# A change to a kernel

A Trainium2 kernel in raw Bass. Each change is traced through the code before it is run; then its result is given, and at the end why.

## The inputs

From the reference program:

~~~python
D_MODEL = 2048
BATCH = 1
SEQ = 256
DEPTH = 1
GRID_W = 64
CTX_LEN = 256
D_MIX = D_MODEL
D_ATTN = D_MIX // 2
D_RWKV = D_MIX - D_ATTN
HEAD_DIM = 64
N_HEADS_A = D_ATTN // HEAD_DIM
N_KV_HEADS = 4
GQA_GROUP = N_HEADS_A // N_KV_HEADS
WINDOW = 128
BLOCK = 128
BAND = BLOCK + 2 * WINDOW
ROPE_BASE = 10000.0
RWKV_HEAD = 64
N_HEADS_R = D_RWKV // RWKV_HEAD
D_DECAY_LORA = max(32, int(round(1.8 * D_RWKV ** 0.5 / 32)) * 32)
D_AAA_LORA = max(32, int(round(1.8 * D_RWKV ** 0.5 / 32)) * 32)
D_GATE_LORA = max(32, int(round(0.6 * D_RWKV ** 0.8 / 32)) * 32)
D_FF = -(-(8 * D_MODEL) // (3 * 256)) * 256
NORM_EPS = 1e-6
LNX_EPS = 64e-5
MASK_VALUE = -1e30
ATTN_SPLITS = (D_ATTN, N_KV_HEADS * HEAD_DIM, N_KV_HEADS * HEAD_DIM)
RWKV_SPLITS = (D_RWKV, D_RWKV, D_RWKV, D_DECAY_LORA, D_DECAY_LORA, D_AAA_LORA, D_AAA_LORA, D_GATE_LORA)
D_IN_ATTN = sum(ATTN_SPLITS)
D_IN_RWKV = sum(RWKV_SPLITS)
D_IN = D_IN_ATTN + D_IN_RWKV
F32 = jnp.float32
DEPTH_2 = 2
def setup_inputs(seed=0):
    out = dict(first_inputs(seed))
    for name, value in second_inputs(seed + 1).items():
        if name != "x":
            out[name + "_2"] = value
    return out
def setup_inputs(seed=0):
    import zlib
    import numpy as np
    out = dict(_drawn_inputs(seed))
    spreads = {}
    factors = {'attn_sink': 8.0,
     'k_a': 4.019,
     'lnx_g': 7.203,
     'lnx_b': 8.0,
     'norm_b_2': 8.0,
     'mem_norm_g_2': 8.0,
     'kv_norm_g_2': 8.0,
     'final_norm_g_2': 2.727}
    for name, (base, spread) in spreads.items():
        noise = np.random.default_rng([zlib.crc32(name.encode()), seed]).standard_normal(out[name].shape)
        drawn = base * np.exp(spread * noise) if base else spread * noise
        out[name] = jnp.asarray(drawn.astype(out[name].dtype))
    for name, factor in factors.items():
        out[name] = (out[name] * factor).astype(out[name].dtype)
    return out
~~~

## The kernel

This version passes the check below. Parts that the changes do not touch are left out, as marked.

~~~python
import itertools
from collections import Counter
from contextlib import ExitStack
import numpy as np
import concourse.bass as bass
from concourse import mybir
F32 = mybir.dt.float32
F32R = mybir.dt.float32r
ALU = mybir.AluOpType
ACT = mybir.ActivationFunctionType
AX = mybir.AxisListType
MUL, ADD, SUB, MAX = ALU.mult, ALU.add, ALU.subtract, ALU.max
T = 256
NRAW = 6
NW = 4
AHEAD = 3
# ... lines 17 to 38 left out
        self.j, self.name, self.nt, self.kg, self.w, self.kind, self.n, self.a = j, name, nt, kg, w, kind, n, a
# ... lines 40 to 46 left out
EARLY = (4, 5, 0, 1, 2)
def weight_stream():
# ... lines 49 to 55 left out
    for kg, before in enumerate(BESIDE_NORM):
# ... lines 57 to 95 left out
    for j, (name, nt, kg) in enumerate(names):
        kind = {"ada": "raw", "adaT": "raw", "w_gd": "tail"}.get(name, "split")
        out.append(Tile(j, name, nt, kg, 160 if name == "w_gd" else 256, kind, n, a))
        n, a = n + (kind != "raw"), a + (kind == "raw")
# ... lines 100 to 108 stand in the diff
        for g in list(live):
            for _ in range(g[1]):
                if next(g[0], "end") == "end":
                    live.remove(g)
                    break
# ... lines 114 to 121 left out
def rest(g):
    for _ in g:
        pass
# ... lines 125 to 130 left out
def limited(g, n):
    for _ in range(n):
        if next(g, "end") == "end":
            return
        yield
def chain(*gens):
    for g in gens:
        yield from g
# ... lines 139 to 153 left out
        self.key, self.banks, self.wide, self.n = key, banks, wide, None
# ... lines 155 to 157 left out
class Program:
# ... lines 159 to 161 left out
        self.A, self.io, self.out, self.sems, self.table = mem.__getitem__, io, out, sems, table
        self.e, self.live = (e, True) if e is not None else (Silent(), False)
        self.seen, self.count, self.i, self.split, self.gate, self.g = {}, Counter(), 0, 0, GATE, 0
        self.fences, self.used, self.ropes, self.turns, self.gated = 0, {}, 0, [], None
        self.ps = self.A("ps")
        self.names()
    def sig(self, name, key, by=1):
        self.count[name] += by
        if self.live:
            assert self.table[name, key] == self.count[name], (name, key)
        else:
            assert (name, key) not in self.table, (name, key)
            self.table[name, key] = self.count[name]
        return self.sems[name]
    def wait_ge(self, name, key):
        if not self.live:
            return
        v = self.table[name, key]
        if v > self.seen.get(name, 0):
            self.seen[name] = v
            self.e.wait_ge(self.sems[name], v)
# ... lines 183 to 187 left out
    def fence(self):
        self.fences += 1
        if self.end_sem:
            self.e.drain().then_inc(self.sig(self.end_sem, self.fences), 1)
        return self.fences
    def wait_fence(self, f):
        for name in ("end_mm", "end_s", "end_v", "end_g"):
            if name != self.end_sem:
                self.wait_ge(name, f)
    def bank(self, b, name, key):
        pass
    def X(self, b):
        return self.ps[:, 4 + b, :]
# ... lines 201 to 204 left out
    def cst(self, name, n):
        o = COLS[name]
        return self.cs[:, o:o + n]
    def names(self):
        A = self.A
        self.cs = A("const")
        self.ident, self.ones, self.blk = self.cst("ident", 128), self.cst("ones", 128), self.cst("blk", 128)
# ... lines 212 to 215 left out
        self.acts = {"HA": (A("hah"), A("hal")), "HB": (A("hbh"), A("hbl"))}
# ... lines 217 to 225 left out
        self.vT = A("vT")
# ... lines 227 to 232 left out
        self.kT, self.qT, self.rT = A("xk"), A("hb_q"), A("hb_r")
# ... lines 234 to 241 left out
        self.yT = self.mix[:, 8:16, :]
# ... lines 243 to 260 left out
        self.wide = [A("ob")[:, i, :] for i in range(2)]
# ... lines 262 to 271 left out
    def schedule(self):
# ... lines 273 to 284 left out
        both = [(fb, 0, "B", 128 * fb, "both", 0) for fb in range(2)]
        xonly = self.xonly
# ... lines 287 to 301 left out
        rest(limited(dense, 1))
        attention = self.attn()
        run_all((limited(dense, 12), 1), (limited(attention, 12), 1))
        run_all((dense, 1), (limited(attention, 20), 1), (self.key_norms(), 1))
        self.rwkv_lora()
        scales = self.key_scales()
        run_all((attention, 1), (limited(scales, 6), 3))
        self.rwkv_load()
# ... lines 310 to 316 stand in the diff
        self.reload_x()
        for n, g in enumerate(outs):
            if n == 5:
                self.silu(1)
            rest(g)
        self.root_of_sums(3)
        for part, (k0, k1) in enumerate(((0, 4), (4, 8), (8, 11))):
            for j in range(2 * k0, 2 * k1):
                gate = self.gemm("ffn1", j, range(4), self.halved("B", "HA"), "v", lambda g, j=j: self.glu_gate(g, j))
# ... lines 326 to 349 left out
    xonly = [(0, 256 * fb, "B", 128 * fb, "HA", 0) for fb in range(2)]
# ... lines 351 to 354 left out
        for _ in g:
# ... lines 356 to 358 left out
        before = None
# ... lines 360 to 393 left out
    def split_ahead(self, i=None):
        for j in range(self.split, min((self.i if i is None else i) + AHEAD + 1, self.gate)):
            if TILES[j].kind != "raw":
                self.split_tile(TILES[j])
            elif TILES[j].name == "adaT":
                self.ada_rows(TILES[j])
            self.split = j + 1
# ... lines 401 to 415 left out
        at = T * (R % 2) if R >= 10 else 0
# ... lines 417 to 427 left out
    def gemm(self, name, nt, kgs, outs, frees, ev, w=256, kbase=0):
        nb = 1 + max(o[0] for o in outs)
        pool = 2 if self.ada_active else 4
        self.g = -(-self.g // nb) * nb
        job = Job((name, nt, kbase), [(self.g + b) % pool for b in range(nb)], outs[0][2][0] == "W")
        self.g += nb
        for b, at in enumerate(job.banks):
            self.bank(at, "ev_" + frees[0], (job.key, b if frees[1:] else 0))
        begun = set()
        kgs = list(kgs)
        for at, kg in enumerate(kgs):
# ... lines 439 to 445 stand in the diff
        ev(job)
    def products(self, t, job, outs, w, kg, begun, final):
        pass
    ada_active = False
    def halved(self, kind, acts):
        return [(i, 0, "WB", 128 * i, acts, 0) if kind == "B" else (i, 0, "WA", 0, acts, i) for i in range(2)]
    def low(self, job):
        return self.ps[:, job.banks[0]:job.banks[0] + 2, T:2 * T]
# ... lines 454 to 460 left out
    def dense(self):
# ... lines 462 to 475 left out
        outs = [(0, 256 * fb, "B", 32 * fb, "HA", 0) for fb in range(2)]
        yield from self.gemm("w_gd", 0, range(4), outs, "v", self.ev_gd, w=160)
        self.ada_active = False
    def nothing(self, *a):
        pass
    def no_steps(self, *a):
        return iter(())
    spills_done = begin = modulation = token_shift_gains = root_of_sums = nothing
    ev_shift2 = ev_kA = ev_vA = ev_q = rotate_q = ev_r = ev_gd = ev_mem = ev_x = glu_gate = swiglu = nothing
    reload_x = reload_x2 = begin_retention = begin_dilated = end = nothing
    normed = attn = no_steps
    def norm_in_place(self, which, r):
# ... lines 488 to 495 stand in the diff
        f, b = (64 * (ck - first) for ck in self.chunks(n))
        return slice(f, f + 64), slice(b + 63, b - 1 if b else None, -1)
    def prepare(self, n):
        self.pre_lw(n, self.take())
        yield
        self.pre_ab(n, self.take())
        yield
        self.pre_decay(n, self.take())
        yield
        self.pre_kd(n)
        yield
        self.pre_kh(n)
        yield
        self.pre_v(n, self.take())
        yield
        self.pre_k(n, self.take())
        yield
        self.pre_b(n, self.take())
        yield
        self.pre_bt(n, self.take())
        yield
        self.pre_x(n, self.take())
        yield
        self.pre_ak(n, self.take())
        yield
        if n >= 4:
            self.pre_btr(n, self.take())
            yield
            self.pre_akr(n, self.take())
            yield
# ... lines 526 to 529 left out
    def advance(self, n):
        k = self.take()
        self.adv_av(n, k)
        yield
        self.adv_r(n, k)
        yield
        self.adv_u(n, self.take())
        yield
        if n >= 4:
            k = self.take()
            self.adv_yz(n, k)
            yield
            self.adv_y(n, k)
            yield
# ... lines 544 to 551 stand in the diff
        yield
        if next(pre, "end") != "end":
            yield
        for _ in range(2):
            if next(pre, "end") != "end":
                yield
            if next(adv, "end") != "end":
                yield
        for _ in adv:
            yield
            if next(pre, "end") != "end":
                yield
        yield from pre
    def invert(self, n):
        for s in range(2):
            self.inv_xt(n, 0, s)
            yield
        for lv in range(1, 6):
            for s in range(2):
                self.inv_t1(n, lv, s)
                yield
            for s in range(2):
                self.inv_x(n, lv, s)
                yield
            for s in range(2):
                self.inv_xt(n, lv, s)
                yield
# ... lines 579 to 582 left out
    def bonus(self):
        self.bonus_begin()
        yield
        for c in range(8):
            self.bonus_a(c, self.take())
            yield
            self.bonus_k(c)
            yield
            self.bonus_v(c, self.take())
            yield
    def even(self, v, lv):
        return v.rearrange("... (b t n) -> ... b t n", t=2, n=2 ** lv)[..., 0, :]
    def odd(self, v, lv):
        return v.rearrange("... (b t n) -> ... b t n", t=2, n=2 ** lv)[..., 1, :]
    def rwkv(self):
# ... lines 598 to 627 stand in the diff
    def tile(self, name, nt, kind, acts, finish):
        m = self.m2
        self.m2 += 1
        return m, self.then_rotate(self.gemm(name, nt, range(4), self.halved(kind, acts), "v2" if finish[:3] == "rot" else "v",
                                             lambda j: self.finish(finish, j, m)))
    def then_rotate(self, g):
        for i, _ in enumerate(g):
# ... lines 635 to 666 left out
        for tiles, after in groups:
# ... lines 668 to 677 left out
        before = None
        for tiles, after in groups:
# ... lines 680 to 695 left out
                        self.tile(wname, q0 + h, "B", "HA", "plain"), self.tile(wname, q0 + 4 + h, "B", "HA", "gated")]
# ... lines 697 to 740 left out
    def project(self, name, which, r, heads, beside):
        outs = [(0, 256 * fb, "B", 128 * fb, "wide", 0) for fb in range(2)]
# ... lines 743 to 745 left out
        mixed = (self.mix_done(name, k) for k in EARLY)
        for _ in range(2):
# ... lines 748 to 767 left out
class Tensor(Program):
    end_sem = "end_mm"
# ... lines 770 to 772 left out
    def bank(self, b, name, key):
        if b in self.leaves:
            self.wait_ge(*self.leaves[b])
        self.leaves[b] = (name, key)
# ... lines 777 to 808 left out
        for fb in range(2):
# ... lines 810 to 812 left out
    def products(self, t, job, outs, w, kg, begun, final):
        hi, lo = (v.rearrange("p (c n) -> p c n", c=4) for v in self.hi_lo(t))
        self.wait_ge("hi", t.n)
        self.wait_ge("lo_g" if t.n % 2 else "lo_v", t.n)
        for kc in range(4):
            for n, (bi, off, kind, c0, acts, tb) in enumerate(outs):
# ... lines 819 to 824 stand in the diff
                    ah, al = (v[:, :, k, :] for v in self.context_and_x)
                else:
                    self.wait_ge(*self.ready[acts, k])
                    ah, al = (v[:, k, :] for v in self.acts[acts])
                if kc == 0 and not begun and job.key in PACED:
                    self.e.matmul(self.G(job.banks[bi])[:, 0:256], self.ident, self.cst("ident", 256), start=True, stop=True, skip_group_check=True)
                if kind[0] == "W":
# ... lines 832 to 835 left out
                    else:
                        r = slice(128 * tb, 128 * tb + 128)
                        both = self.A("whl")[:, :, t.n % NW, 256 * kc:256 * kc + 256]
# ... lines 839 to 862 left out
        for fb in range(2):
# ... lines 864 to 866 left out
        for fb in range(2):
# ... lines 868 to 914 left out
    def key_norms(self):
# ... lines 916 to 919 left out
        for c in range(8):
            self.wait_ge("kk_s", ("sq", c))
# ... lines 922 to 926 left out
    def key_scales(self):
        squares = self.A("sq")
        for c in range(8):
            self.bank(c % 2, "kk_v", ("kk", c))
            self.wait_ge("kk_s", ("wide", c))
# ... lines 932 to 935 left out
    def bonus_a(self, c, k):
        aup = self.A("aup")
        self.bank(k, "out_s", (c, "th"))
        self.bank(k + 1, "out_s", (c, "th"))
        for d, h in enumerate(HALF):
            m = self.e.matmul(self.ps[:, k + d, 0:256], aup[h, 128 * c:128 * c + 128], self.wdad[h, 1, 256:512],
                              start=True, stop=True, skip_group_check=True)
# ... lines 943 to 949 stand in the diff
        self.wait_ge("ev_v", (("w_gd", 0, 0), ("g", 1)))
        self.e.matmul(o, gup[:, 128 * c:128 * c + 128], self.gd[:, 0, :], start=True, stop=False)
        self.e.matmul(o, gup2[96:128, 128 * c:128 * c + 128], self.gd[96:128, 1, :], start=False, stop=True).then_inc(self.sig("out_mm", (c, "gate")), 1)
        self.wait_ge("out_v", (c, "rk3"))
        self.e.matmul(self.ps[:, k + 1, 0:256], self.blk, self.rk[:, c % 4, :], start=True, stop=True).then_inc(self.sig("out_mm", (c, "rk")), 1)
    def two_banks(self, k, name, key):
        self.bank(k, name, key)
        self.bank(k + 1, name, key)
        return self.ps[:, k:k + 2, :].rearrange("p x (c n) -> p x c n", c=8)
    def pre_lw(self, n, k):
# ... lines 960 to 966 left out
        m.then_inc(self.sig("pre_mm", (n, "lw")), 1)
# ... lines 968 to 1007 left out
    def pre_bt(self, n, k):
        bh, ar = self.joint["u"], self.sets[n % 2]["ar"]
# ... lines 1010 to 1012 left out
    def pre_x(self, n, k):
        bh, ar = self.joint["u"], self.sets[n % 2]["ar"]
# ... lines 1015 to 1020 left out
    def pre_btr(self, n, k):
        bh, arr = self.joint["u"], self.sets[n % 2]["arr"]
# ... lines 1023 to 1029 left out
    def inv_t1(self, n, lv, s):
# ... lines 1031 to 1038 left out
        m.then_inc(self.sig("inv_mm", (n, lv, s, "T1")), 1)
    def inv_x(self, n, lv, s):
        q, T1, o = self.sets[n % 2], self.joint["T1"], self.x_bank(s).rearrange("p t (a n) -> p t a n", a=4)
        self.wait_ge("inv_v", (n, lv, s, "T1"))
# ... lines 1043 to 1046 left out
        m.then_inc(self.sig("inv_mm", (n, lv, s, "x")), 1)
    def inv_xt(self, n, lv, s):
        X, o = self.A(f"X{n % 2}")[:, 512 * s:512 * s + 512], self.inv_bank(s)
        if lv:
            self.wait_ge("inv_v", (n, lv, s, "x"))
        else:
            self.wait_ge("pre_v", (n, "X"))
            if n:
                self.wait_ge("inv_s", (n - 1, 5, s))
        for a in range(4):
            at = 128 * (a % 2)
            m = self.e.transpose(o[:, a // 2, at:at + 128], X[:, 128 * a:128 * a + 128], self.ident)
# ... lines 1059 to 1064 stand in the diff
        for s in range(2):
            for c in range(8):
                for d, h in enumerate(HALF):
                    m = self.e.matmul(o[HALF[c % 2], d, 4 * s + c // 2, :], q["AKA"][h, s, c, :], q["vtok"][h, c, s, :],
                                      start=s == 0 and c < 2, stop=n == 0, skip_group_check=True)
        if n == 0:
            m.then_inc(self.sig("adv_mm", (n, "R")), 1)
    def adv_r(self, n, k):
        q, Z, o = self.sets[n % 2], self.joint["Z"], self.r_out
        if n:
            self.wait_ge("adv_v", (n - 1, "z"))
            for crossed in range(2):
# ... lines 1077 to 1081 left out
                if crossed:
                    m.then_inc(self.sig("adv_mm", (n, "R")), 1)
                else:
                    m.then_inc(self.sig("adv_mm", (n, "AV")), 1)
                    self.wait_ge("adv_mm", (n, "AV"))
# ... lines 1087 to 1112 left out
    def adv_z(self, n, k):
# ... lines 1114 to 1117 left out
        self.wait_ge("adv_s", (n, "U"))
        self.by_token(o, self.tokens_of(n, "btok"), self.solved, False, True).then_inc(self.sig("adv_mm", (n, "Z")), 1)
    def adv_yz(self, n, k):
        q, Z = self.sets[n % 2], self.joint["Z"]
        self.y_out = o = self.two_banks(k, "adv_s" if n < 6 else "adv_v", (n, "y"))
        self.wait_ge("pre_v", (n, "arr1"))
        for c in range(8):
            for d in range(2):
                for r in HALF:
                    m = self.e.matmul(o[r, d, c, :], Z[r, d, c, :], q["arr"][r, d, c, :], start=c == 0, stop=False, skip_group_check=True)
        m.then_inc(self.sig("adv_mm", (n, "YZ")), 1)
    def adv_y(self, n, k):
        o = self.y_out
        self.wait_ge("adv_mm", (n, "YZ"))
        self.wait_ge("pre_v", (n, "AKAr"))
        self.by_token(o, self.tokens_of(n, "vtok"), self.pairs_of(n, "AKAr"), False, False)
# ... lines 1134 to 1147 stand in the diff
        yield
    def split_mix(self, key, dst, c, n, src):
        for k in range(c, c + n):
            self.ready[dst, k] = (low_of_mix(key), key)
    def add_squares(self):
# ... lines 1153 to 1156 left out
        sq = self.work4[4 + n % 3]
# ... lines 1158 to 1236 left out
    def dil_head(self, ms, c, h, last):
        at = lambda m: self.ring[m % len(self.ring)]
        qs, ks, vs = ([at(m) for m in ms[3 * i:3 * i + 3]] for i in range(3))
        ob = h % 2
# ... lines 1241 to 1271 left out
class Scalar(Program):
    own_sem, end_sem = "own_s", "end_s"
    def act(self, out, in_, func, **kw):
        return self.e.activation(out, in_, func, **kw)
# ... lines 1276 to 1291 left out
    def root(self, r):
        bank, group = (self.X(2), 3) if r < 3 else (self.X(0), 7)
# ... lines 1294 to 1297 left out
    def rooted(self, out, in_, scale, i):
        return self.act(out, in_, ACT.Sqrt, scale=scale, bias=self.cst("eps", 2)[:, i:i + 1])
# ... lines 1300 to 1315 left out
    def silu(self, again):
        self.wait_ge("ld_c2" if again else "ld_c", 0)
        self.act(self.silu_half[again], self.silu_in, ACT.Tanh, scale=0.5).then_inc(self.sig("silu_s", ("rows", again)), 1)
    def ada_part(self, nt, last):
# ... lines 1320 to 1322 left out
        self.act(self.part(nt), self.G(self.ada_bank(nt))[:, 0:256], ACT.Copy).then_inc(self.sig("part_s", nt), 1)
    def split_tile(self, t):
        hi, lo = self.hi_lo(t)
# ... lines 1326 to 1333 stand in the diff
        if m >= 6:
            self.wait_ge(f"spill{m % 6}", m - 6)
        self.act(self.spill[m % 6].rearrange("p (c n) -> p c n", c=2), self.low(job), ACT.Copy).then_inc(self.sig("ev_s", (job.key, "low")), 1)
# ... lines 1337 to 1339 left out
    def ev_shift2(self, job, dst, c, f):
        self.wait_ge("mm", job.n)
        self.wait_ge("gain_v", "ts")
        for fb in range(2):
            self.act(dst[:, c + fb, :], self.G(job.banks[fb]), ACT.Copy,
                     scale=self.ts_rem[:, f + fb:f + fb + 1]).then_inc(self.sig("own_part", (job.key, fb)), 1)
    def rope_raw(self, R, bank, off, w, scale, key):
        if R >= 4:
            self.wait_ge("rope_v", (R - 4, "add"))
        self.act(self.tm[R % 4], self.G(bank)[:, off:off + w], ACT.Copy, scale=scale).then_inc(self.sig("ev_s", key), 1)
    def ev_kA(self, job):
        self.wait_ge("mm", job.n)
        for fb in range(2):
            self.act(self.kA[:, fb, 256:512], self.G(job.banks[fb])[:, 0:256], ACT.Copy).then_inc(self.sig("ev_s", (job.key, ("c", fb))), 1)
# ... lines 1354 to 1362 left out
        for fb in range(2):
            self.rope_raw(self.ropes, job.banks[0], 256 * fb, 256, 0.125, (job.key, fb - 1))
            self.ropes += 1
    def ev_r(self, job, n):
        self.wait_ge("mm", job.n)
        self.wait_fence(self.hb_free)
        for fb in range(2):
            f = 2 * n + fb
            self.act(self.rT[:, f, :], self.G(job.banks[0])[:, 256 * fb:256 * fb + 256], ACT.Copy,
                     scale=self.ts_rem[:, f:f + 1]).then_inc(self.sig("own_part", (job.key, fb)), 1)
    def ev_gd(self, job):
        self.wait_ge("mm", job.n)
        self.wait_ge("ada_end", BY_PE[-1])
        for fb in range(2):
            self.act(self.gd[:, fb, :], self.G(job.banks[0])[:, 256 * fb:256 * fb + 256], ACT.Copy,
                     scale=self.ts_rem[:, 26 + fb:27 + fb]).then_inc(self.sig("own_part", (job.key, fb)), 1)
        for fb in range(2):
# ... lines 1380 to 1426 left out
    def rwkv_load(self):
# ... lines 1428 to 1434 left out
    def rwkv_lora(self):
# ... lines 1436 to 1443 left out
    def rwkv_begin(self):
# ... lines 1445 to 1458 left out
    def key_scales(self):
        inverse = self.A("inv")
        self.wait_ge("mm", self.used["HA"])
        for c in range(8):
            self.wait_ge("kk_v", "rc")
            self.act(self.A("sq")[:, c, :].rearrange("p (b h n) -> p b h n", b=4, h=2),
                     inverse[:, :, c, :].unsqueeze(3).to_broadcast([128, 4, 2, 64]), ACT.Copy).then_inc(self.sig("kk_s", ("wide", c)), 1)
            yield
    def bonus_begin(self):
        self.wait_ge("pre_mm", (7, "lw"))
# ... lines 1469 to 1471 left out
        self.wait_ge("pre_mm", (7, "ab"))
        self.wait_ge("pre_v", (7, "arr1"))
        self.wait_ge("inv_mm", (6, 5, 1, "T1"))
    def bonus_a(self, c, k):
        self.wait_ge("out_mm", (c, "a"))
        if c >= 2:
            self.wait_ge("out_v", (c - 2, "rk0"))
        for d in range(2):
            at = 32 + 8 * d + c
            self.act(self.th[:, c % 2, d, :], self.ps[:, k + d, 0:256], ACT.Tanh, bias=self.cols[:, at:at + 1],
                     scale=0.5).then_inc(self.sig("out_s", (c, "th" if d else "th0")), 1)
    def bonus_k(self, c):
        rk = self.rk[:, c % 4, :]
        self.wait_ge("out_v", (c, "rk0"))
# ... lines 1486 to 1492 stand in the diff
        else:
            self.wait_ge("adv_mm", self.last_adv(n - 2))
    def pre_lw(self, n, k):
        lw = self.A("lw")
        self.wait_ge("pre_v", (n, "lw1"))
        self.act(lw, lw, ACT.Tanh, scale=0.5).then_inc(self.sig("pre_s", (n, "lw0")), 1)
        self.wait_ge("pre_s", (n, "lw0"))
        self.act(lw, lw, ACT.Identity, scale=-0.5 * DECAY, bias=self.A("hk")[:, 16:17]).then_inc(self.sig("pre_s", (n, "lw")), 1)
    def pre_ab(self, n, k):
        t = self.A("t")
        self.wait_ge("pre_v", (n, "ab1"))
        self.act(t, t, ACT.Tanh, scale=0.5).then_inc(self.sig("pre_s", (n, "t")), 1)
    def pre_decay(self, n, k):
        L = self.ps[:, k:k + 2, :].rearrange("p x (c n) -> p x c n", c=8)
        self.wait_ge("pre_mm", (n, "L"))
        if n:
            self.wait_ge("pre_v", (n - 1, "bh"))
        self.act(self.joint["Pinv"], L, ACT.Exp, scale=-1.0).then_inc(self.sig("pre_s", (n, "Pinv")), 1)
# ... lines 1511 to 1514 left out
        self.act(v[:, 0], self.vT[:, :, 64 * n:64 * n + 64], ACT.Copy).then_inc(self.sig("pre_s", (n, "vf")), 1)
# ... lines 1516 to 1520 left out
    def pre_k(self, n, k):
        self.wait_ge("pre_mm", (n, "k"))
        self.act(self.A(f"ktok{n % 2}"), self.pair(k), ACT.Copy).then_inc(self.sig("pre_s", (n, "kt")), 1)
    def pre_b(self, n, k):
        self.wait_ge("pre_mm", (n, "b"))
        self.act(self.A(f"btok{n % 2}"), self.pair(k), ACT.Copy).then_inc(self.sig("pre_s", (n, "btok")), 1)
    def inv_xt(self, n, lv, s):
        Xt = self.A(f"Xt{n % 2}")[:, 512 * s:512 * s + 512]
        self.wait_ge("inv_mm", (n, lv, s, "Xt"))
        if lv == 0:
            self.wait_done(n)
        self.act(Xt.rearrange("p (b m) -> p b m", b=2), self.inv_bank(s), ACT.Copy).then_inc(self.sig("inv_s", (n, lv, s)), 1)
    def adv_r(self, n, k):
        self.wait_ge("adv_mm", (n, "R"))
        if n:
            self.wait_ge("adv_mm", (n - 1, "U"))
        self.act(self.A("R"), self.pair(k), ACT.Copy).then_inc(self.sig("adv_s", (n, "R")), 1)
    def adv_u(self, n, k):
        self.wait_ge("adv_mm", (n, "U"))
        if n:
            self.wait_ge("adv_mm", self.last_adv(n - 1))
        self.act(self.A("U"), self.pair(k), ACT.Copy).then_inc(self.sig("adv_s", (n, "U")), 1)
    def adv_y(self, n, k):
        if n < 6:
# ... lines 1545 to 1570 stand in the diff
            for last in self.used_before.values():
                self.wait_ge("mm", last)
            b = key[0] == "w_out_b"
            if key[1] >= 4:
                self.wait_ge("mh_v", (7 if b else 3, "mix"))
            elif b:
                self.wait_ge("dh_v", (4 * key[1] + 3, "mix"))
            else:
                self.wait_ge("rh_g", 2 * key[1] + 1)
        self.act(self.acts[dst][0][:, c:c + n, :], self.mix[:, src:src + n, :], ACT.Copy).then_inc(self.sig("sp_hi", key), 1)
# ... lines 1581 to 1584 left out
    def ev_x(self, job, n, gate, r):
# ... lines 1586 to 1591 left out
        if r == 4:
            for c in range(2):
                at = 2 * n + c
                self.act(self.work4[4 + n % 3][:, 2 + c, :], self.xt[:, at, :], ACT.Square,
                         scale=self.cst("final1", 16)[:, at:at + 1]).then_inc(self.sig("sq_s", (5, n) if c else (5, n, 0)), 1)
# ... lines 1597 to 1626 left out
        at = 8 * lay + n
# ... lines 1628 to 1705 left out
class Vector(Program):
    own_sem, end_sem = "own_v", "end_v"
    def tt(self, out, a, b, op):
        return self.e.tensor_tensor(out, a, b, op)
    def stt(self, *a):
        return self.e.scalar_tensor_tensor(*a)
# ... lines 1712 to 1805 left out
        for t, at in ((0, 0), (1, 16)):
# ... lines 1807 to 1822 left out
        for fb in range(2):
# ... lines 1824 to 1833 left out
        for fb in range(2):
# ... lines 1835 to 1837 left out
        for fb in range(2):
# ... lines 1839 to 1841 left out
        for fb in range(2):
# ... lines 1843 to 1846 left out
        for fb in range(2):
            self.wait_ge("own_part", (job.key, 1))
            self.shifted(self.gd[:, fb, :], self.G(job.banks[0])[:, 256 * fb:256 * fb + 256], 26 + fb, 1, (job.key, fb - 1), (job.key, "p", fb))
        for fb in range(2):
            self.wait_ge("own_part", (job.key, "t", fb))
            self.ts1(self.gd[:, fb, :], self.gd[:, fb, :], 0.5, 0.5, MUL, ADD).then_inc(self.sig("ev_v", (job.key, ("g", fb))), 1)
    def attn(self):
# ... lines 1854 to 1868 left out
        def soft(j):
            p, k = self.pbuf[j % 2], 8 * (j % 8)
            rs, es = self.cols[:, k + 4:k + 6], self.cols[:, k + 6:k + 8]
# ... lines 1872 to 1893 left out
    def rwkv_begin(self):
# ... lines 1895 to 1973 left out
        self.e.tensor_copy(self.pcs[n % 2], self.x16(self.PP)[:, :, 64]).then_inc(self.sig("pre_v", (n, "pc")), 1)
# ... lines 1975 to 1984 left out
    def pre_x(self, n, k):
        X = fc16(self.A(f"X{n % 2}"))
# ... lines 1987 to 2005 left out
    def inv_t1(self, n, lv, s):
        T1 = self.A("T1")[:, 512 * s:512 * s + 512]
# ... lines 2008 to 2011 left out
    def inv_x(self, n, lv, s):
        X = self.A(f"X{n % 2}")[:, 512 * s:512 * s + 512].rearrange("p (a t b e n) -> p a t b e n", a=4, t=2, e=2, n=2 ** lv)[:, :, :, :, 0, :]
# ... lines 2014 to 2022 left out
    def adv_z(self, n, k):
        Z, z16, pc = self.A("Z"), fc16(self.A("Z")), bcol(self.pcs[n % 2], 16, 64)
        self.wait_ge("adv_mm", (n, "Z"))
        if n == 0:
            self.wait_ge("pre_v", (n, "pc"))
            self.tt(z16, self.bank16(k), pc, MUL).then_inc(self.sig("adv_v", (n, "z")), 1)
        else:
            self.tt(Z, Z, self.pair(k), ADD).then_inc(self.sig("adv_v", (n, "z1")), 1)
            self.wait_ge("adv_v", (n, "z1"))
            self.tt(z16, z16, pc, MUL).then_inc(self.sig("adv_v", (n, "z")), 1)
    def bonus_begin(self):
        self.wait_ge("inv_mm", (6, 5, 1, "Xt"))
    def bonus_a(self, c, k):
        rk = self.rk[:, c % 4, :]
        self.wait_ge("out_s", (c, "th"))
        if c >= 4:
            self.wait_ge("out_mm", (c - 4, "rk"))
        self.tt(rk, self.th[:, c % 2, 0, :], self.th[:, c % 2, 1, :], ADD).then_inc(self.sig("out_v", (c, "rk0")), 1)
    def bonus_k(self, c):
        rk, rkc = self.rk[:, c % 4, :], self.cst("r_k", 8)[:, c:c + 1]
        self.wait_ge("out_s", (c, "rk1"))
        self.tt(rk, rk, self.kT[:, c, 256:512], MUL).then_inc(self.sig("out_v", (c, "rk2")), 1)
        self.wait_ge("out_v", (c, "rk2"))
# ... lines 2046 to 2072 stand in the diff
            hi, lo = (v[:, c:c + n, :] for v in self.acts[dst])
            self.wait_ge("sp_hi", key)
            self.tt(lo, self.mix[:, src:src + n, :], hi.bitcast(F32), SUB).then_inc(self.sig("sp_lo_v", key), 1)
    def ev_x(self, job, n, gate, r):
        self.wait_ge("mm", job.n)
        self.wait_ge("ld_x3" if job.key[0] == "w_out_b" else "ld_x2", 0)
        if gate is not None:
            self.wait_ge("mod_v", 23 if gate == 2 else 47)
# ... lines 2081 to 2084 left out
        for fb, part, key in parts:
# ... lines 2086 to 2157 left out
    def softmax_rows(self, name, of, acts, p, k, scale):
        mx, nm, rs = (self.cols[:, k + i:k + i + 1] for i in range(3))
# ... lines 2160 to 2166 left out
    def mem_head(self, h, mk, mv, mq, mg, ch):
# ... lines 2168 to 2171 left out
        mx, nm, rs = (self.cols[:, k + 2 * i:k + 2 * i + 2] for i in range(3))
# ... lines 2173 to 2207 left out
    def dil_head(self, ms, c, h, last):
        ob, g = h % 2, self.ring[ms[9] % len(self.ring)]
# ... lines 2210 to 2229 left out
class Gpsimd(Program):
    own_sem, end_sem = "own_g", "end_g"
    def tt(self, out, a, b, op):
        return self.e.tensor_tensor(out, a, b, op)
# ... lines 2234 to 2256 left out
        for fb in range(2):
# ... lines 2258 to 2261 left out
        for fb in range(2):
            self.rope_cos(self.ropes, ("ev_s", (job.key, fb - 1)), self.qT[:, 2 * n + fb, :], self.cosr)
            self.ropes += 1
    def split_mix(self, key, dst, c, n, src):
        if low_of_mix(key) == "sp_lo_g":
            hi, lo = (v[:, c:c + n, :] for v in self.acts[dst])
            self.wait_ge("sp_hi", key)
            self.tt(lo, self.mix[:, src:src + n, :], hi.bitcast(F32), SUB).then_inc(self.sig("sp_lo_g", key), 1)
# ... lines 2270 to 2292 left out
class Sync(Program):
    def schedule(self):
        A, io = self.A, self.io
# ... lines 2296 to 2300 left out
        for t in TILES:
# ... lines 2302 to 2305 left out
                self.e.dma_start(self.silu_in, io["c_rows"]).then_inc(self.sig("ld_c", 0, 16), 16)
            if t.j == 146:
                self.e.dma_start(self.phc[:, 0:1024], io["attn_c"]).then_inc(self.sig("ld_attn", 0, 16), 16)
# ... lines 2309 to 2317 stand in the diff
                    self.wait_ge("ada_mm" if old.name == "ada" else "ada_v", old.a)
                else:
                    self.wait_ge("hi", old.n)
                    self.wait_ge("lo_g" if old.n % 2 else "lo_v", old.n)
            src = io[t.name][t.nt, t.kg] if t.kind != "tail" else io[t.name][t.kg]
# ... lines 2323 to 2339 left out
def memory(nc, base):
    m = {}
    def at(name, off, shape, dt=F32):
        m[name] = nc.alloc_sbuf_tensor_at(name, [128, *shape], dt, offset=base + off)[:]
    K = 1024
# ... lines 2345 to 2347 left out
    x, hbh, hbl, hah, hal, mx = 56 * K, 72 * K, 88 * K, 104 * K, 120 * K, 136 * K
# ... lines 2349 to 2393 left out
    at("sq", hal, [8, 512])
    at("sq2", mx + 8 * K, [2, 512])
    at("inv", c - 6144, [4, 8, 2])
    at("gate0", mx + 20 * K, [4, T])
# ... lines 2398 to 2405 stand in the diff
    with ExitStack() as ctx:
        sems = {n: ctx.enter_context(nc.semaphore(n)) for n in SEMAPHORES}
        base = -(-nc.sbuf_base // 32) * 32
        mem = memory(nc, base)
        mem["ps"] = ctx.enter_context(nc.psum_tensor("ps", [128, 8, 512], F32))[:]
        table = {}
        for kind in (Sync, Tensor, Vector, Scalar, Gpsimd):
            kind(mem, io, out, sems, table).schedule()
# ... lines 2414 to 2468 left out
def kernel(**inputs):
# ... lines 2470 to 2474 left out
    w_in, w_out = g["w_in"][0], g["w_out"][0]
# ... lines 2476 to 2482 left out
    val = dict(sel=tab["sel"], eps=np.broadcast_to(np.array([[1e-6, 64e-5]], np.float32), (128, 2)), ident=tab["ident"], ones=tab["ones"], blk=tab["blk"], rot32=tab["rot32"], rot128=tab["rot128"], c=cc,
# ... lines 2484 to 2488 left out
               lnx_b=columns(g["lnx_b"][0]), sink=np.broadcast_to(g["attn_sink"][0][heads][None, :], (128, 16)))
# ... lines 2490 to 2517 left out
~~~

## The check

Each version is built for the chip and then run in the instruction-level simulator with its race detector on. The run must end, and the outputs must be finite and agree with the reference within bounds. A version can fail by a data race, a semaphore race, a deadlock, NaN or inf, wrong values, a read of memory that it has not written, or a refusal by the build. The simulator fills memory that was never written with NaN and refuses most reads of bytes that still belong to an earlier tile. The race detector takes semaphore waits and drains, with what follows from them, as order. Queue order serves between TensorE's matmuls and transposes, except in the row-tile case below; on another engine it does not order a compute instruction's write after an earlier compute instruction's read, whatever the distance. It also counts as data races, when nothing orders them, two engines on one PSUM bank and 32-partition quadrant, reads included; two matmuls from different row tiles of one tiling mode into one bank and quadrant; and two Pool instructions in which different Q7 cores both read or both write the same 16 partitions, the cores being counted from each operand's start partition. A wait on an engine's compute instruction covers its earlier compute instructions. Most reads of SBUF or PSUM bytes last written under another tensor's name are refused, padding included.

## Change 1, to the kernel above

~~~diff
--- before.py
+++ after.py
@@ -100,9 +100,11 @@
     return out
 TILES = weight_stream()
 GATE = next(t.j for t in TILES if t.name == "w_out")
-RWKV_DONE = 4
-EARLY_LOADS = {GATE + i: (2 + i, free) for i, free in enumerate((
-    ("pre_mm", (7, "v")), ("pre_v", (7, "bh")), ("inv_mm", (7, 5, 1, "Xt")), ("inv_mm", (7, 5, 1, "T1"))))}
+EARLY_LOADS = {GATE + i: (at, free) for i, (at, free) in enumerate((
+    (2, ("pre_mm", (7, "v"))), (3, ("pre_v", (7, "bh"))), (4, ("inv_mm", (7, 5, 1, "Xt"))), (5, ("inv_mm", (7, 5, 1, "T1"))),
+    (0, ("adv_mm", (7, "U"))), (1, ("adv_mm", (5, "Z")))))}
+EARLY_SPLITS = {GATE + i: free for i, free in enumerate((
+    ("inv_mm", (7, 5, 1, "x")), ("adv_mm", (7, "U")), ("adv_mm", (7, "Y")), ("adv_mm", (7, "Y"))))}
 def run_all(*gens):
     live = list(gens)
     while live:
@@ -310,7 +312,8 @@
         rest(scales)
         self.rwkv()
         self.sums = None
-        outs = [self.gemm("w_out", n, range(4), xonly if n < 4 else self.halved("B", "HA"), "v" if n < 4 else "v2",
+        mixed = [(fb, off, kind, c0, "mixed", i) for fb, off, kind, c0, _, i in xonly]
+        outs = [self.gemm("w_out", n, range(4), mixed if n < 4 else self.halved("B", "mixed"), "v" if n < 4 else "v2",
                           lambda j, n=n: self.ev_x(j, n, 2, 3)) for n in range(8)]
         self.rwkv_out(outs)
         self.f2 = self.fence()
@@ -439,7 +442,7 @@
             t = self.next_tile(name, nt, kg)
             self.products(t, job, outs, w, kg - kbase, begun, at == len(kgs) - 1)
             for o in outs:
-                for a in ("HA", "HB") if o[4] in ("wide", "both") else (o[4],):
+                for a in ("HA", "HB") if o[4] in ("wide", "both", "mixed") else (o[4],):
                     self.used[a] = t.n
             job.n = t.n
             yield
@@ -488,8 +491,8 @@
         yield from range(16)
     def take(self):
         self.pairs_taken += 1
-        return 2 * (self.pairs_taken % 2)
-    pairs_taken = 0
+        return self.first_pair + 2 * (self.pairs_taken % 2)
+    pairs_taken = first_pair = 0
     def chunks(self, n):
         return n, 3 - n if n < 4 else 11 - n
     def tokens(self, n, first=0):
@@ -544,8 +547,8 @@
         if n < 7:
             self.adv_z(n, self.take())
             yield
-    def woven(self, n):
-        adv, pre = self.advance(n), self.preps[n + 2]
+    def woven(self, n, pre):
+        adv = self.advance(n)
         next(adv)
         yield
         next(adv)
@@ -598,30 +601,42 @@
         self.f0 = self.fence()
         self.rwkv_begin()
         self.fr = self.fence()
-        self.preps = [self.prepare(n) for n in range(8)] + [self.bonus(), iter(())]
-        rest(self.preps[0])
-        run_all((self.preps[1], 1), (self.invert(0), 2))
-        for n in range(8):
-            run_all((self.woven(n), 1), (self.invert(n + 1) if n < 7 else iter(()), 2))
+        preps = [self.prepare(n) for n in range(8)]
+        bonus = self.bonus()
+        preps.append(chain(limited(bonus, 13), self.split_attention(), limited(bonus, 6)))
+        rest(preps[0])
+        run_all((preps[1], 1), (self.invert(0), 2))
+        for n in range(7):
+            run_all((self.woven(n, preps[n + 2]), 1), (self.invert(n + 1), 2))
+        self.last_step(bonus)
+    def split_attention(self):
+        for c in (0, 4):
+            self.split_mix(("att", c), "HB", 8 + c, 4, c)
+            yield
+    def last_step(self, bonus):
+        self.first_pair = 4
+        self.gate = GATE + 1
+        self.split_ahead()
+        adv = self.advance(7)
+        rest(limited(adv, 2))
+        rest(limited(bonus, 3))
+        rest(limited(adv, 1))
+        self.gate = GATE + 2
+        self.split_ahead()
+        rest(bonus)
+        rest(adv)
     def rwkv_out(self, outs):
-        self.f1 = self.fence()
-        assert self.f1 == RWKV_DONE
-        self.out_begin()
         self.gate = len(TILES)
-        self.split_mix(("att", 0), "HA", 0, 4, 0)
-        self.split_ahead(self.i - AHEAD)
-        self.split_mix(("att", 4), "HA", 4, 4, 4)
-        self.split_ahead()
         finished = chain(alternate(*[self.out_mean(p) for p in range(4)]), *[self.out_rest(c) for c in range(8)])
-        run_all((finished, 2), (chain(*[limited(g, 2) for g in outs[:4]]), 1))
+        run_all((finished, 4), (chain(*[limited(g, 2) for g in outs[:4]]), 1))
     bonus_begin = bonus_a = bonus_k = bonus_v = nothing
     def key_norms(self):
         yield from range(10)
     def key_scales(self):
         yield from range(8)
     def out_mean(self, p):
-        yield from range(3)
-    rwkv_lora = rwkv_load = rwkv_begin = out_begin = split_mix = nothing
+        yield from range(4)
+    rwkv_lora = rwkv_load = rwkv_begin = split_mix = nothing
     out_rest = no_steps
     pre_lw = pre_ab = pre_decay = pre_v = pre_kd = pre_kh = pre_k = pre_b = pre_bt = pre_x = pre_xt = pre_ak = pre_btr = pre_akr = nothing
     adv_av = adv_r = adv_u = adv_z = adv_yz = adv_y = inv_t1 = inv_x = inv_xt = nothing
@@ -819,6 +834,9 @@
                 k = kg * 4 + kc
                 if acts == "wide":
                     acts, k = ("HA", k) if k < 16 else ("HB", k - 16)
+                if acts == "mixed":
+                    acts = "HB" if k < 8 else "HA"
+                    k = k + 8 if k < 8 else k
                 if acts == "both":
                     self.wait_ge(*self.ready["HA", k])
                     self.wait_ge(*self.ready["HB", k])
@@ -943,7 +961,7 @@
         m.then_inc(self.sig("out_mm", (c, "a")), 1)
     def bonus_v(self, c, k):
         gup, gup2 = self.A("gup"), self.A("gup2")
-        self.bank(k, "out_s", (c, "gate"))
+        self.bank(k, "out_v", (c, "gated"))
         self.bank(k + 1, "out_v", (c, "bonus"))
         o = self.ps[:, k, 0:256]
         self.wait_ge("ld_gup", 1)
@@ -1059,6 +1077,9 @@
         m.then_inc(self.sig("inv_mm", (n, lv, s, "Xt")), 1)
     def adv_av(self, n, k):
         q = self.sets[n % 2]
+        if n == 7:
+            for s in range(2):
+                self.wait_ge("inv_s", (7, 5, s))
         self.r_out = o = self.two_banks(k, "adv_s", (n, "R"))
         self.wait_ge("pre_v", (n, "AKA"))
         self.wait_ge("pre_s", (n, "vt"))
@@ -1134,14 +1155,22 @@
         self.wait_ge("adv_s", (n, "U"))
         self.by_token(o, self.solved, self.pairs_of(n, "BTr"), False, True).then_inc(self.sig("adv_mm", (n, "Y")), 1)
     def out_mean(self, p):
-        y = self.yT[:, 2 * p:2 * p + 2, :].rearrange("p c n -> p (c n)")
-        self.wait_fence(self.f1)
-        self.bank(4 + p, "out_s", (p, "rt"))
-        self.e.matmul(self.X(p), self.blk, y, start=True, stop=True).then_inc(self.sig("out_mm", (p, "m")), 1)
+        y, o = self.yT[:, 2 * p:2 * p + 2, :].rearrange("p c n -> p (c n)"), self.X(p)
+        self.wait_ge("adv_v", (7, "y"))
+        self.bank(4 + p, "out_v", (2 * p + 1, "y1"))
+        self.e.matmul(o, self.blk, y, start=True, stop=True).then_inc(self.sig("out_mm", (p, "m")), 1)
         yield
         self.wait_ge("out_s", (p, "sq"))
-        self.e.matmul(self.X(p), self.blk, self.wide[p % 2], start=True, stop=True).then_inc(self.sig("out_mm", (p, "v")), 1)
-        yield
+        for j in range(4):
+            m = self.e.matmul(o[:, 2 * j:2 * j + 2], self.wide[p % 2][:, 128 * j:128 * j + 128], self.blk[:, ::64], start=True, stop=True)
+        m.then_inc(self.sig("out_mm", (p, "v")), 1)
+        yield
+        yield
+        self.wait_ge("out_s", (p, "wide"))
+        for j in range(4):
+            at = slice(128 * j, 128 * j + 128)
+            m = self.e.transpose(o[:, at], self.A("mu")[:, 512 * p:512 * p + 512][:, at], self.ident)
+        m.then_inc(self.sig("out_mm", (p, "rsT")), 1)
         yield
     def out_rest(self, c):
         self.split_mix(("rw", c), "HA", 8 + c, 1, 8 + c)
@@ -1326,8 +1355,8 @@
         self.wait_ge(f"raw{t.j % NRAW}", t.j)
         if t.n >= NW:
             self.wait_ge("mm", t.n - NW)
-        if t.j >= GATE:
-            self.wait_fence(self.f1)
+        if t.j in EARLY_SPLITS:
+            self.wait_ge(*EARLY_SPLITS[t.j])
         self.act(hi, self.raw_of(t), ACT.Copy).then_inc(self.sig("hi", t.n), 1)
     def ev_mem(self, job, m):
         self.wait_ge("mm", job.n)
@@ -1486,7 +1515,7 @@
         self.act(rk, rk, ACT.Identity, scale=self.cols[:, 16 + c:17 + c], bias=self.cols[:, 24 + c:25 + c]).then_inc(self.sig("out_s", (c, "rk1")), 1)
     def bonus_v(self, c, k):
         self.wait_ge("out_mm", (c, "gate"))
-        self.act(self.A(f"gate{c // 4}")[:, c % 4, :], self.ps[:, k, 0:256], ACT.Copy).then_inc(self.sig("out_s", (c, "gate")), 1)
+        self.act(self.A(f"gate{c // 4}")[:, c % 4, :], self.ps[:, k, 0:256], ACT.Copy, scale=self.cst("lnx_g", 8)[:, c:c + 1]).then_inc(self.sig("out_s", (c, "gate")), 1)
     def wait_done(self, n):
         if n < 2:
             self.wait_fence(self.fr)
@@ -1545,26 +1574,27 @@
             self.wait_ge("adv_mm", (n, "Y"))
             for d, tx in enumerate(self.tokens(n, 4)):
                 self.act(self.yT[:, :, tx], fc(self.ps[:, k + d, :]), ACT.Copy).then_inc(self.sig("adv_s", (n, "y" if d else "y0")), 1)
-    def out_begin(self):
-        self.wait_fence(self.f1)
     def out_mean(self, p):
-        y = self.yT[:, 2 * p:2 * p + 2, :].rearrange("p c n -> p (c n)")
+        y, rs = self.yT[:, 2 * p:2 * p + 2, :].rearrange("p c n -> p (c n)"), self.A("rs")[:, 8 * p:8 * p + 8]
         yield
         self.wait_ge("out_v", (p, "y"))
         if p >= 2:
             self.wait_ge("out_mm", (p - 2, "v"))
         self.act(self.wide[p % 2], y, ACT.Square).then_inc(self.sig("out_s", (p, "sq")), 1)
         yield
-        mu = self.A("mu")[:, 512 * p:512 * p + 512]
         self.wait_ge("out_mm", (p, "v"))
-        self.rooted(mu, self.X(p), 1.0 / 64, 1).then_inc(self.sig("out_s", (p, "rt")), 1)
+        self.rooted(rs, self.X(p)[:, 0:8], 1.0 / 64, 1).then_inc(self.sig("out_s", (p, "rt")), 1)
+        yield
+        self.wait_ge("out_v", (p, "rs"))
+        self.act(self.A("mu")[:, 512 * p:512 * p + 512].rearrange("p (j n) -> p j n", j=8),
+                 rs.unsqueeze(2).to_broadcast([128, 8, 64]), ACT.Copy).then_inc(self.sig("out_s", (p, "wide")), 1)
         yield
     def out_rest(self, c):
         self.split_mix(("rw", c), "HA", 8 + c, 1, 8 + c)
         yield
     def split_mix(self, key, dst, c, n, src):
         if key[0] == "att":
-            self.wait_fence(self.f1)
+            self.wait_ge("adv_mm", (6, "Z"))
         elif key[0] == "rw":
             self.wait_ge("out_v", (key[1], "y3"))
         else:
@@ -2046,27 +2076,32 @@
         self.stt(rk, rk, rkc, self.rT[:, c, :], MUL, MUL).then_inc(self.sig("out_v", (c, "rk3")), 1)
     def bonus_v(self, c, k):
         self.wait_ge("out_mm", (c, "rk"))
-        self.tt(self.rT[:, c, :], self.ps[:, k + 1, 0:256], self.vT[:, c, 256:512], MUL).then_inc(self.sig("out_v", (c, "bonus")), 1)
+        b = self.rT[:, c, :]
+        self.tt(b, self.ps[:, k + 1, 0:256], self.vT[:, c, 256:512], MUL).then_inc(self.sig("out_v", (c, "bonus")), 1)
+        self.wait_ge("out_v", (c, "bonus"))
+        self.wait_ge("out_s", (c, "gate"))
+        self.stt(b, b, self.cst("lnx_b", 8)[:, c:c + 1], self.ps[:, k, 0:256], ADD, MUL).then_inc(self.sig("out_v", (c, "gated")), 1)
     def out_mean(self, p):
-        y = self.yT[:, 2 * p:2 * p + 2, :].rearrange("p c n -> p (c n)")
-        b = self.X(p)
+        y, rs = self.yT[:, 2 * p:2 * p + 2, :].rearrange("p c n -> p (c n)"), self.A("rs")[:, 8 * p:8 * p + 8]
+        gate = self.A(f"gate{p // 2}")[:, 2 * (p % 2):2 * (p % 2) + 2, :].rearrange("p c n -> p (c n)")
         self.wait_ge("out_mm", (p, "m"))
-        self.stt(y, b, -1.0 / 64, y, MUL, ADD).then_inc(self.sig("out_v", (p, "y")), 1)
-        yield
-        yield
-        mu = self.A("mu")[:, 512 * p:512 * p + 512]
+        self.wait_ge("adv_v", (7, "y"))
+        self.stt(y, self.X(p), -1.0 / 64, y, MUL, ADD).then_inc(self.sig("out_v", (p, "y")), 1)
+        yield
+        self.wait_ge("out_s", (p, "sq"))
+        self.tt(y, y, gate, MUL).then_inc(self.sig("out_v", (p, "yg")), 1)
+        yield
         self.wait_ge("out_s", (p, "rt"))
-        self.e.reciprocal(mu, mu).then_inc(self.sig("out_v", (p, "rs")), 1)
+        self.e.reciprocal(rs, rs).then_inc(self.sig("out_v", (p, "rs")), 1)
+        yield
         yield
     def out_rest(self, c):
-        y = self.yT[:, c, :]
-        self.wait_ge("out_v", (c // 2, "rs"))
-        self.stt(y, y, self.cst("lnx_g", 8)[:, c:c + 1], self.A("mu")[:, 256 * c:256 * c + 256], MUL, MUL).then_inc(self.sig("out_v", (c, "y1")), 1)
+        y, p = self.yT[:, c, :], c // 2
+        self.wait_ge("out_v", (p, "yg"))
+        self.wait_ge("out_mm", (p, "rsT"))
+        self.tt(y, y, self.X(p)[:, 256 * (c % 2):256 * (c % 2) + 256], MUL).then_inc(self.sig("out_v", (c, "y1")), 1)
         self.wait_ge("out_v", (c, "y1"))
-        self.stt(y, y, self.cst("lnx_b", 8)[:, c:c + 1], self.rT[:, c, :], ADD, ADD).then_inc(self.sig("out_v", (c, "y2")), 1)
-        self.wait_ge("out_v", (c, "y2"))
-        self.wait_ge("out_s", (c, "gate"))
-        self.tt(y, y, self.A(f"gate{c // 4}")[:, c % 4, :], MUL).then_inc(self.sig("out_v", (c, "y3")), 1)
+        self.tt(y, y, self.rT[:, c, :], ADD).then_inc(self.sig("out_v", (c, "y3")), 1)
         yield
     def split_mix(self, key, dst, c, n, src):
         if low_of_mix(key) == "sp_lo_v":
@@ -2309,9 +2344,6 @@
             if t.j in EARLY_LOADS:
                 assert t.j % NRAW == EARLY_LOADS[t.j][0]
                 self.wait_ge(*EARLY_LOADS[t.j][1])
-            if t.j == GATE + len(EARLY_LOADS):
-                for end in ("end_mm", "end_s", "end_v", "end_g"):
-                    self.wait_ge(end, RWKV_DONE)
             if t.j >= NRAW:
                 old = TILES[t.j - NRAW]
                 if old.kind == "raw":
@@ -2398,8 +2430,9 @@
     at("gate1", c - 6144, [4, T])
     at("gup", wk + 16384, [1024])
     at("gup2", wk + 20480, [1024])
-    at("mu", hbh + 8192, [2048])
-    at("ob", hbl + 8192, [2, 512])
+    at("mu", hal, [2048])
+    at("ob", hal + 8192, [2, 512])
+    at("rs", c - 6144 + 4352, [32])
     assert wk + 7680 * 4 + base <= 229344, wk + 7680 * 4 + base
     return m
 def bass_program(nc, io, out):
~~~

### Trace

1. Hunks in order.
- Constants: `EARLY_LOADS` covers raw slots 2,3,4,5,0,1; new `EARLY_SPLITS` for four tiles; `RWKV_DONE` goes.
- `schedule`: `w_out` reads acts "mixed".
- `gemm`: `used` marks HA and HB.
- `take`: gains `first_pair`.
- `woven`, `rwkv`, `last_step`, `rwkv_out`: attention split and splits of `GATE`, `GATE+1` move into RWKV; last step uses banks 4-7; fence f1 goes.
- `products`: index map for "mixed".
- Tensor: `bonus_v` leaf, `adv_av` waits at n=7, `out_mean` with 8-column sums and transposes.
- Scalar: split waits, gate scaled by `lnx_g`, `out_mean`, `split_mix` wait.
- Vector: `bonus_v`, `out_mean`, `out_rest` algebra.
- Sync: fence wait removed.
- Memory: `mu` to hal, `ob` to hal+8192, `rs` at c-6144+4352.

2. Loads. The slots 2,3,4,5,0,1 for GATE..GATE+5 are consecutive modulo 6, as the assert on `t.j % NRAW` needs if the first four held. From GATE+6 on, a load waits for hi and lo of tile j-6 (for `ada_mm` or `ada_v` where that tile is raw), which itself waited. Sync blocks at GATE+4 on `("adv_mm", (7, "U"))`. Does U(7) need tile GATE+4? Before U, only tile GATE is split, loaded earlier. No cycle. Which RWKV tensors lie in slots 0 and 1 is in left-out lines.

3. Splits. `last_step` sets gate to GATE+1 and splits GATE, waiting on `inv_mm (7,5,1,"x")`. `invert(7)` ran to its end beside `woven(6)`, so this is queued earlier. Then `limited(adv, 2)` runs av and r, three steps run bonus 6, one runs u, and GATE+1 waits for U(7), queued just before. GATE+2 and GATE+3 wait for Y(7), split only in the w_out stage. GATE+4 waits `mm` of GATE, covering slot reuse. No cycle. The map of `whl` slots is left out.

4. Generator counts. `bonus` has 1+24 steps. `limited(bonus, 13)` runs begin and c=0..3; 6 more run c=4,5; `last_step` runs 3 (c=6) and the rest (c=7). `limited` calls `next` exactly n times, so no step is lost.

5. Attention split in `woven(6)`. Scalar waits `adv_mm (6,"Z")` at pre step 14. Z(6) needs `adv_s (6,"U")` from Scalar. By the time adv ends, about 5 pre steps have run; the split comes in `yield from pre`, after adv. Vector's lo comes after its own `adv_z(6)`. No deadlock. It writes hbh and hbl from +8192; hb_q and hb_r offsets and the set tensors are left out, so whether a later reader remains cannot be settled here.

6. Banks at n=7. takes with `first_pair` 4 alternate A, B: adv av/r A, bonus_a(6) B, bonus_v(6) A, u B, bonus_a(7) A, bonus_v(7) B, yz/y A. Each is guarded by `bank`: bonus_v(6) waits `adv_s (7,"R")`, bonus_v(7) waits `adv_s (7,"U")`, both issued earlier on Scalar. Banks 4-7 were the inversion's, without leaves perhaps. `adv_av` waits `inv_s (7,5,s)` for both s; the last transposes waited for `inv_v ... "x"`, and inv_x for T1. So all inversion readers are closed.

7. `bonus_v`. Scalar and Vector both read bank k. Is that a bank conflict? Vector waits `out_s (c,"gate")` before the `stt`, so they are ordered, and the leaf "gated" follows both. The in-place b is preceded by a wait on "bonus". One PSUM tensor input per `stt`: legal.

8. Algebra. Old: ((y·rs·g + b) + bonus)·gate. New: y·(gate·g)·rs + (bonus + b)·gate. `self.stt(b, b, lnx_b, ps, ADD, MUL)` gives (bonus+b)·gate. Equal up to rounding. The square is taken before the gate multiply: Vector waits `out_s (p,"sq")` before "yg".

9. Shapes of the variance. For j=0..3, stationary `wide[:, 128j:128j+128]` (features × tokens) and `blk[:, ::64]` (columns 0 and 64) give [128 tokens, 2 heads] at columns 2j, 2j+1. `rs` holds 8 values; widened, `mu[token, 128j+64h+i] = rs[token, 2j+h]`; its transpose lands at o[:, 128j..] as feature × token. c=2p takes columns 0:256, c=2p+1 256:512. Right. The four `start=True` clear the bank's written bits, not data, per the Trainium skill's PSUM page, and nothing accumulates.

10. Bank order in `out_mean`. m waits `adv_v (7,"y")` and the leaf; Vector reads; v waits "sq", which waited `out_v (p,"y")`; Scalar reads 0:8; transposes wait "wide", later than "rt" on Scalar; Vector `out_rest` waits "rsT". Tensor's `mu` read follows "wide", whose RAW on rs is closed by `out_v (p,"rs")`. A same-engine read needs a wait on VectorE, as the skill says: "yg" reads y through "sq", which waited on "y"; y1 waits "yg"; y3 waits "y1", and its rT value "gated" is earlier in out_v.

11. `mu`, `ob` in hal. Can the first write meet RWKV readers? It follows `out_v (0,"y")` ← m(0) ← `adv_v (7,"y")` ← Y(7), Tensor's last RWKV matmul; bonus 7 precedes it on Tensor and Vector. HA lo chunk 8 lies at hal+8192, on `ob`. Its writer waits `sp_hi`, hence y3(0) on Vector, and Vector's chain runs all `out_mean` first, including the wait for `out_s (3,"rt")`, which waited v(3). So all `ob` reads are over. mu covers only lo chunks 0-7, which "mixed" never reads.

12. "mixed": k<8 reads HB[k+8], split with dst "HB", 8+c; k≥8 reads HA[k]. `k` is set anew within the outs loop. kg 0 and 1 need attention only; kg 2 and 3 are outside `limited(g, 2)`, so no wait on an unqueued `out_rest`.

13. Interleave at 4:1. Each `out_mean` has four yields on every engine. If `alternate` is round robin: m×4, tile, v×4, tile, empty, tile, rsT×4. Scalar sq(2) waits v(0), queued ahead of any further tile; split of GATE+4 waits mm(GATE), before v on Tensor. No cycle.

14. `rs` occupies c-6144+4352..+4480, above gate1's end at +4096 and `inv`'s +256; the other tenants of this area are left out. Fence numbers are relative, and the fence `self.f2` still comes before `reload_x`. Other uses of f1 are not visible in printed lines.

15. Weighing. Deadlock, bank conflicts, algebra and shapes all close in printed lines. What stays open is placement: the HB upper halves at `adv_mm (6,"Z")`, slots 0 and 1, `whl` slots. The riskiest visible access is `ob` under HA lo chunks 8-11, closed by Vector's wait on `out_s (3,"rt")` ahead of y3(0). No printed line shows a fault; a pass is forecast, with an unordered overlap in the early writes as the main alternative.

Verdict before the run: it passes the check (chance of passing: 75 in 100).

### Result

The version passed the check. It also gave the right result on a Trainium2 chip.

## Why change 1 passed

A near version deadlocked:

~~~text
DeadlockException: Deadlock detected!
simulate(): machine quiescent with 43 timeline(s) still parked — deadlock:
  core 0 I-14333: parked on SemWait { wait: SyncWait { sync_type: semaphore, id: 186, ant_name: Some("adv_v"), wait_mode: sem_ge_imm, wait_value: Some(17), wait_reg: None }, receive_overhead_ns: 29 }
  core 0 I-33831: parked on SemWait { wait: SyncWait { sync_type: semaphore, id: 187, ant_name: Some("out_mm"), wait_mode: sem_ge_imm, wait_value: Some(24), wait_reg: None }, receive_overhead_ns: 7 }
[cut]
~~~

From that version to this one:

~~~diff
--- before.py
+++ after.py
@@ -604,5 +604,5 @@
         preps = [self.prepare(n) for n in range(8)]
         bonus = self.bonus()
-        preps.append(chain(limited(bonus, 13), self.split_attention(), limited(bonus, 3)))
+        preps.append(chain(limited(bonus, 13), self.split_attention(), limited(bonus, 6)))
         rest(preps[0])
         run_all((preps[1], 1), (self.invert(0), 2))
@@ -624,6 +624,4 @@
         self.gate = GATE + 2
         self.split_ahead()
-        rest(limited(bonus, 3))
-        rest(limited(adv, 1))
         rest(bonus)
         rest(adv)
~~~

The riskiest place is `last_step`. `take` alternates only two pairs, and `advance` holds the pair taken for `adv_yz` until `adv_y`. Here the takes run: av/r first pair, `bonus_a(6)` second, `bonus_v(6)` first, u second, `bonus_a(7)` first, `bonus_v(7)` second, yz/y first. `rest(bonus)` before `rest(adv)` leaves no take between yz and y, and every bank leaf met before that names work already queued.

The near version queued `rest(limited(adv, 1))`, which is yz, before `rest(bonus)`. Then yz held the first pair, `bonus_a(7)` took the second, and `bonus_v(7)` took the first again. Its `self.bank(k, ...)` waits for yz's leaf `("adv_v", (7, "y"))`, but TensorE queues Y(7), which that leaf needs, only afterwards.

The message fits. The printed z counts give 1+6·2 = 13, and two y increments each at steps 6 and 7 make 17; that pair of increments is inferred, as VectorE's `adv_y` is left out. `out_mm` 24 = 8·3 is `(7, "rk")`, the wait of VectorE's `bonus_v(7)`. The engines are likely TensorE and VectorE, since the message names neither. The rule comes from the code: a pair's leaf must not depend on an instruction queued later on the waiting engine.

The trace in hindsight. The forecast was right. Step 6 decided it: it lists the takes, ends with "yz/y A", and closes the leaves of both `bonus_v` calls with work queued earlier. It does not say that yz holds its pair until y, so the near fault is closed only by its list. Steps 2, 3 and 5 left the raw slots, `whl` slots and HB upper halves open, and step 14 the neighbours of `rs`; the simulator pass settles these for the checker, and the chip run gave the right result too. Step 6's "without leaves perhaps", step 13's round robin and step 14's relative fence numbers were guesses over left-out lines.

To carry over. When generators that share two alternating PSUM pairs are re-interleaved, list every take by hand. Check that no other take of a pair falls between the first and last matmul of a group holding it, since its leaf may wait on a matmul queued later on the same engine.
